# A layer with gated linear attention, a linear recurrence and feed-forward network

A Trainium2 kernel in raw Bass, and a series of changes to it. Each change is traced through the code, then its result is given.

Weights pass through two slots of `w_raw` as numbered units: ACT rounds each into `w_hi` (`w_rounded`), DVE forms the remainder `w_lo` (`w_split`), and PE sums three products of high and low parts and raises `unit_done`. PE accumulates in `pp[0]` to `pp[3]`, each 1024 float32 columns; two of them take the projections by unit parity while `pp[2]` and `pp[3]` hold the attention, gate and branch products. The attention runs 4 heads of 8 chunk pairs with a running state in `s_raw`, after which come the recurrence over `LGROUPS` groups, the merge of both branches, the output product and the feed-forward network. Each engine follows its own instruction stream, and counting semaphores order the streams against each other. Where an engine reuses its own data, it also waits for its own earlier increments, for example through `Order.after`.

## The inputs

The reference program's inputs, by name, type and shape:

~~~text
x: float32 [1, 1024, 1024]
attn_norm: float32 [1, 1024]
w_in: float32 [1, 1024, 7824]
gla_wf2: float32 [1, 16, 512]
gla_bf2: float32 [1, 512]
gla_onorm: float32 [1, 256]
gla_wo: float32 [1, 1024, 1024]
lru_conv_w: float32 [1, 4, 1344]
lru_conv_b: float32 [1, 1344]
lru_wa: float32 [1, 8, 168, 168]
lru_ba: float32 [1, 1344]
lru_wx: float32 [1, 8, 168, 168]
lru_bx: float32 [1, 1344]
lru_a_param: float32 [1, 1344]
lru_wo: float32 [1, 1344, 1024]
w_out: float32 [1, 1024, 1024]
ffn_norm: float32 [1, 1024]
ffn_wup: float32 [1, 1024, 6144]
ffn_conv_w: float32 [1, 3, 6144]
ffn_conv_b: float32 [1, 6144]
ffn_wdown: float32 [1, 3072, 1024]
final_norm: float32 [1024]
~~~

## The kernel

This version passes the check below. Parts that the changes do not touch are left out, as marked.

~~~python
from contextlib import ExitStack
import concourse.bass as bass
from concourse import mybir
F32 = mybir.dt.float32
F32R = mybir.dt.float32r
ALU = mybir.AluOpType
ACT = mybir.ActivationFunctionType
P = 128
D = 1024
S = 1024
KD = D // P
HALF = 512
EPS = 1e-6
HEADS, DK, DV, CHUNK = 4, 128, 256, 64
RANK = 16
PAIRS = S // P
GATE_NORM = 16.0
LW = 1344
BW = LW // 8
LT = 112
LTILES = LW // LT
LGROUPS = LTILES // 3
FF = 3 * D
FT = FF // P
C_Q = 0
C_K = C_Q + HEADS * DK
C_V = C_K + HEADS * DK
C_G = C_V + HEADS * DV
C_F = C_G + HEADS * DV
C_LX = C_F + RANK
C_LG = C_LX + LW
C_GA = C_LG + LW
C_GB = C_GA + D
U_F = 0
U_QKV0 = 1
U_HEAD = U_QKV0 + 4
U_G3 = U_HEAD + 6 * (HEADS - 1)
U_YA = U_G3 + 2
U_LRU = U_YA + 2 * KD
U_GB = U_LRU + 8 * LGROUPS
U_YB = U_GB + KD
U_OUT = U_YB + 2 * KD
U_UP = U_OUT + 2 * KD
U_DN = U_UP + 2 * FT
U_END = U_DN + 2 * FT
A_NORM, A_BF2, A_ONORM, A_FNORM, A_FB, A_W2 = 0, 8, 12, 14, 22, 70
N_A = A_W2 + 2 * FT
N_B = 4 * FT
L_W, L_B, L_BA, L_BX, L_AP = 0, 4 * LTILES, 5 * LTILES, 6 * LTILES, 7 * LTILES
N_L = 8 * LTILES
class Unit:
    def __init__(self, const, per=0, i=None, extra=(0, 0), apart=(0, 0)):
        self.const, self.per, self.i, self.extra, self.apart = const, per, i, extra, apart
    def __add__(self, n):
        return Unit(self.const + n, self.per, self.i, self.extra, self.apart)
    def value(self, const, per):
        return const if self.i is None else self.i * per + const
    def slot(self):
        return self.const % 2
    def done(self, n=1):
        return self.value(self.const + n, self.per)
    def loaded(self):
        return self.value(16 * (self.const // 2 + 1 + 3 * self.extra[0]), 8 * self.per + 48 * self.extra[1])
    def ps(self, n=0):
        return self.value(self.const // 2 + n - self.apart[0], self.per // 2 - self.apart[1])
def lru_unit(g, r):
    return Unit(U_LRU + r, 8, g, extra=(int(r >= 6), 1), apart=(int(r >= 8), 1))
def gb_uses(slot):
    return sum(1 for u in range(U_YB) if u % 2 == slot) - LGROUPS
def late_unit(const, per=0, i=None, apart=LGROUPS):
    return Unit(const, per, i, extra=(LGROUPS, 0), apart=(apart, 0))
class Order:
    def __init__(self, eng, sem):
        self.eng, self.sem, self.base, self.n = eng, sem, 0, 0
    def after(self, ins):
        ins.then_inc(self.sem, 1)
        self.n += 1
        self.eng.wait_ge(self.sem, self.base + self.n)
    def enter(self, i, per):
        self.saved = (self.base, self.n, per)
        self.base, self.n = i * per + (self.base + self.n), 0
    def leave(self, times):
        base, n, per = self.saved
        assert self.n == per, (self.n, per)
        self.base, self.n = base + n + per * times, 0
def build(nc, x, attn_norm, w_in, gla_wf2, gla_bf2, gla_onorm, gla_wo, lru_conv_w, lru_conv_b,
# ... lines 87 to 90 left out
    with ctx:
        def sb(name, shape, dt=F32, scope=ctx):
            return scope.enter_context(nc.sbuf_tensor(name, shape, dt))
        def sem(name):
            return ctx.enter_context(nc.semaphore(name))
# ... lines 96 to 203 left out
        pp = [ctx.enter_context(nc.psum_tensor(f"pp{i}", [P, 1024], F32)) for i in range(4)]
        at_ps, o_ps = pp[2][:, 0:P], pp[2][:, HALF:HALF + DV]
        tr_ps, ds_ps = pp[3][:, 0:P + DV], pp[3][:, HALF:2 * HALF]
        m_dram = nc.dram_tensor("m_scratch", [P, KD, S], F32, kind="Internal").ap()
        x2_dram = nc.dram_tensor("x2_scratch", [P, KD, S], F32, kind="Internal").ap()
# ... lines 209 to 289 left out
        def gla_q(t, p, c):
            return t[:, p * 256 + c * P:p * 256 + (c + 1) * P]
        def gla_q_tokens(t, p):
            return t[:, p * 256:p * 256 + 384].rearrange("a (c x) -> a c x", x=192)[:, :, 0:CHUNK]
        def q_chunks(t, c):
            return t[:, 0:PAIRS * 256].rearrange("a (p x) -> a p x", x=256)[
                :, :, c * 192:c * 192 + CHUNK]
        def chunks(t, c):
            return t[:, :].rearrange("a (p x) -> a p x", x=P)[:, :, c * CHUNK:(c + 1) * CHUNK]
        def f32(ap):
            return ap.bitcast(F32)
        def cols(src, c0, n):
            return src[0].rearrange("(k p) e -> p k e", p=P)[:, :, ds(c0, n)]
        @block.sync
        def _(sp):
# ... lines 305 to 317 left out
            def load(u, src, rows=P, shape=None):
                if u.const >= 2:
                    sp.wait_ge(w_split, u.done(-1))
                    sp.sem_inc(slots_freed, 1)
                else:
# ... lines 323 to 327 left out
            def load_cols(u, w, c0, n=P):
                load(u, cols(w, c0, n), shape=(KD, n))
# ... lines 330 to 335 left out
            def load_g(u, h):
                load_cols(u, w_in, h * DV + C_G)
                load_cols(u + 1, w_in, h * DV + (C_G + P))
# ... lines 339 to 384 left out
        def _(pool):
# ... lines 386 to 390 left out
            nc.gpsimd.affine_select(out=ident[:, :], in_=ident[:, :], compare_op=ALU.not_equal, fill=1.0,
                                    base=0, pattern=[[-1, P]], channel_multiplier=1).then_inc(setup, 1)
            nc.gpsimd.affine_select(out=causal[:, :], in_=causal[:, :], compare_op=ALU.is_ge, fill=0.0,
                                    base=0, pattern=[[1, P]], channel_multiplier=-1).then_inc(setup, 1)
            pool.wait_ge(setup, 6)
            nc.gpsimd.memset(causal[0:CHUNK, CHUNK:P], 0.0).then_inc(setup, 1)
# ... lines 397 to 400 left out
            with pool.Fori(0, LGROUPS) as g:
                for r in (6, 7):
                    u = lru_unit(g, r)
                    pool.wait_ge(w_split, u.done(-1))
                    pool.sem_inc(gate_slots_freed, 1)
                    nc.gpsimd.memset(w_raw[:, u.slot(), :], 0.0).then_inc(zeroed, 1)
# ... lines 407 to 423 left out
        def _(act):
            order = Order(act, act_order)
            fn = nc.scalar.activation
            def round_unit(u):
                act.wait_ge(w_loaded[u.slot()], u.loaded())
                if u.const >= 2:
                    act.wait_ge(unit_done, u.done(-1))
                fn(w_hi[:, u.slot(), :], w_raw[:, u.slot(), :], ACT.Copy).then_inc(w_rounded, 1)
            def rsqrt_seed(n0, n1, nth):
                act.wait_ge(ms_ready, nth)
                order.after(fn(rs[:, n0:n1], ms[:, n0:n1], ACT.Ln))
                fn(rs[:, n0:n1], rs[:, n0:n1], ACT.Exp, scale=-0.5).then_inc(rs0_ready, 1)
            def round_transposed(dst, xr, t, nth):
                act.wait_ge(xr_ready, nth)
                fn(dst[:, :, t * P:(t + 1) * P], xr[:, t % 2, :].rearrange("p (k c) -> p k c", c=P),
                   ACT.Copy).then_inc(xr_rounded, 1)
# ... lines 440 to 443 left out
            for t in range(KD):
                act.wait_ge(x_loaded[t], 16)
                fn(h_lo[:, t, :], x_in[:, t, :], ACT.Square, accum_out=sumsq[:, t:t + 1]).then_inc(squared, 1)
                if t % 4 == 3:
                    rsqrt_seed(t - 3, t + 1, t // 4 + 1)
            round_unit(Unit(U_F))
            for t in range(KD):
                round_transposed(h_hi, xr1, t, t + 1)
            round_unit(Unit(U_QKV0))
            def gla_gate(u, h, d):
                act.wait_ge(unit_done, (u + d).done())
                act.wait_ge(og_ready, h * 2)
                fn(sg[:, d, :], pp[(u + d).slot()][:, :], ACT.Tanh, scale=0.5).then_inc(g_tanh, 1)
            def gla_qkv(u, h, final):
                act.wait_ge(z_ready, h + 1)
                fn(g1[:, :], pp[2][:, :], ACT.Abs, bias=vec_a[:, ds(h + A_BF2, 1)]).then_inc(z_abs, 1)
                act.wait_ge(z_abs, h + 1)
                order.after(fn(g1[:, :], g1[:, :], ACT.Exp, scale=-1.0))
                fn(g1[:, :], g1[:, :], ACT.Ln, bias=1.0).then_inc(sp_ready, 1)
                round_unit(u + 1)
                if final:
                    rsqrt_seed(0, PAIRS, h + 2)
                act.wait_ge(cum_ready, h + 1)
                fn(g1[:, :], cum[:, :], ACT.Exp, scale=1.0 / GATE_NORM).then_inc(gates_ready, 1)
                fn(g2[:, :], cum[:, :], ACT.Exp, scale=-1.0 / GATE_NORM).then_inc(gates_ready, 1)
                fn(decay[:, :], cum[:, CHUNK - 1:S:CHUNK], ACT.Exp, scale=1.0 / GATE_NORM)
                act.wait_ge(bdiff_ready, h + 1)
                fn(ks[:, :], ks[:, :], ACT.Exp, scale=1.0 / GATE_NORM).then_inc(gates_ready, 1)
                act.wait_ge(ps_free[u.slot()], u.ps(1))
                fn(q_chunks(q_hi, 0), chunks(g1, 0), ACT.Copy)
                fn(q_chunks(q_hi, 1), chunks(g1, 1), ACT.Copy).then_inc(qk_rounded, 1)
                round_unit(u + 2)
                act.wait_ge(ps_free[(u + 1).slot()], (u + 1).ps(1))
                fn(k_hi[:, :], g2[:, :], ACT.Copy).then_inc(qk_rounded, 1)
                round_unit(u + 3)
                for d in range(2):
                    v = u + (2 + d)
                    act.wait_ge(unit_done, v.done())
                    if d == 0 and final:
                        act.wait_ge(oT_ready, h * 2)
                    fn(vo[:, :, d * P:(d + 1) * P], pp[v.slot()][:, :].rearrange("p (n c) -> p n c", c=P),
                       ACT.Copy).then_inc(ps_free[v.slot()], 1)
                    if d == 0:
                        round_unit(u + 4)
            def gla_steps(u, h):
                for p in range(PAIRS):
                    n = h * PAIRS + p
                    if p % 4 == 0:
                        round_unit(u + (1 + p // 4))
                    act.wait_ge(tr_ready, n + 1)
                    act.wait_ge(o_ready, n)
                    fn(kt_hi[0:CHUNK, 0, :], tr_ps[0:CHUNK, 0:P], ACT.Copy)
                    fn(kt_hi[CHUNK:P, 1, :], tr_ps[CHUNK:P, 0:P], ACT.Copy)
                    fn(v_hi[:, :], tr_ps[:, P:], ACT.Copy).then_inc(kv_rounded, 1)
                    act.wait_ge(at_masked, n + 1)
                    fn(at_hi[:, :], at_raw[:, :], ACT.Copy).then_inc(at_rounded, 1)
                    if p == 5:
                        gla_gate(u, h, 0)
                    act.wait_ge(s_updated, n * 2 + 1)
                    fn(s_hi[:, 1, :], s_raw[:, :], ACT.Copy).then_inc(s_rounded, 1)
                    act.wait_ge(o_ready, n + 1)
                    order.after(fn(vo[:, p, :], o_ps, ACT.Copy))
                    fn(squares[:, :], vo[:, p, :], ACT.Square, accum_out=sumsq[:, p:p + 1]).then_inc(o_stored, 1)
                    act.wait_ge(s_updated, n * 2 + 2)
                    fn(s_hi[:, 0, :], s_raw[:, :], ACT.Copy).then_inc(s_rounded, 1)
                gla_gate(u, h, 1)
            gla_qkv(Unit(U_QKV0), 0, False)
# ... lines 511 to 516 left out
            rsqrt_seed(0, PAIRS, 2 + HEADS)
            act.wait_ge(og_ready, 2 * HEADS)
            for k in range(KD):
                fn(og_hi[:, k, :], og_raw[:, k, :], ACT.Copy).then_inc(og_rounded, 1)
            with act.Fori(0, KD) as c:
                u = Unit(U_YA, 2, c)
                round_unit(u + 1)
                act.wait_ge(unit_done, u.done())
                act.wait_ge(ps_free[(u + 1).slot()], (u + 1).ps())
                fn(t_a[:, :], pp[u.slot()][:, :], ACT.Tanh, scale=0.5).then_inc(ps_free[u.slot()], 1)
                round_unit(u + 2)
            act.wait_ge(m_stored, 16 * KD)
            with act.Fori(0, LGROUPS) as g:
                order.enter(g, 3)
                for r in range(6):
                    round_unit(lru_unit(g, r + 1))
                    if r >= 3:
                        u = lru_unit(g, r)
                        act.wait_ge(unit_done, u.done())
                        fn(hl[:, ds(g * 3 + (r - 3), 1), :].rearrange("p a s -> p (a s)"),
                           pp[u.slot()][0:LT, :], ACT.Gelu_apprx_tanh).then_inc(ps_free[u.slot()], 1)
                round_unit(lru_unit(g, 7))
                act.wait_ge(xc_split, g * 3 + 1)
                for o in range(3):
                    if o == 2:
# ... lines 542 to 556 left out
            with act.Fori(0, KD // 2) as c:
                for r in range(2):
                    u = late_unit(U_GB + r, 2, c)
                    round_unit(u + 1)
                    act.wait_ge(unit_done, u.done())
                    fn(t_b[:, ds(c * 2 + r, 1), :].rearrange("p a s -> p (a s)"), pp[u.slot()][:, :],
                       ACT.Tanh, scale=0.5).then_inc(ps_free[u.slot()], 1)
# ... lines 564 to 573 left out
            def contract(raw, a_hi, nk, u0, scale, ready, nth, last):
                for half in range(2):
                    def step(kk, r, more=True):
                        k = kk * 2 + r
                        u = late_unit(u0 + half * nk + r, 2, kk) if not isinstance(kk, int) else \
                            late_unit(u0 + half * nk + 2 * kk + r)
                        if half == 0:
                            act.wait_ge(ready, k + 1)
                        act.wait_ge(unit_done, u.done(-1))
                        fn(a_hi[:, u.slot(), :], raw[:, ds(k, 1), half * HALF:(half + 1) * HALF].rearrange(
                            "p a s -> p (a s)"), ACT.Copy, scale=scale).then_inc(a_rounded, 1)
                        if more:
                            round_unit(u + 1)
                    end = nk // 2 - (1 if last and half else 0)
                    with act.Fori(0, end) as kk:
                        step(kk, 0)
                        step(kk, 1)
                    if last and half:
                        step(end, 0)
                        step(end, 1, more=False)
            contract(m, ao_hi, KD, U_OUT, 0.5, m_ready, 0, False)
            for t in range(KD):
                act.wait_ge(acc_stored, t + 1)
                act.wait_ge(squared, KD + t)
                fn(yb[:, :], x2[:, t, :], ACT.Square, accum_out=sumsq[:, t:t + 1]).then_inc(squared, 1)
                if t % 4 == 3:
                    rsqrt_seed(t - 3, t + 1, 2 + HEADS + t // 4 + 1)
            for t in range(KD):
                round_transposed(g_hi, xr2, t, KD + t + 1)
            act.wait_ge(x2_saved, 16 * KD)
            with act.Fori(0, FT) as j:
                u = late_unit(U_UP, 2, j, apart=LGROUPS + 2 * KD)
                round_unit(u + 1)
                act.wait_ge(unit_done, u.done())
                act.wait_ge(hid_ready, j)
                fn(ug[:, :], pp[u.slot()][:, :], ACT.Identity, scale=vec_a[:, ds(j + A_W2, 1)],
                   bias=vec_a[:, ds(j + A_FB, 1)]).then_inc(u_first, 1)
                round_unit(u + 2)
                act.wait_ge(ps_free[u.slot()], u.ps(1))
                fn(ug[:, :], ug[:, :], ACT.Gelu_apprx_tanh).then_inc(u_gelu, 1)
                v = u + 1
                act.wait_ge(unit_done, v.done())
                fn(uv[:, :], pp[v.slot()][:, :], ACT.Identity, scale=vec_a[:, ds(j + (A_W2 + FT), 1)],
                   bias=vec_a[:, ds(j + (A_FB + FT), 1)]).then_inc(u_first, 1)
            contract(hid, ad_hi, FT, U_DN, 1.0, hid_ready, 2 * KD, True)
            for t in range(KD):
                act.wait_ge(acc_stored, KD + t + 1)
                act.wait_ge(squared, 2 * KD + t)
                fn(junk[:, :], y[:, t, :], ACT.Square, accum_out=sumsq[:, t:t + 1]).then_inc(squared, 1)
                if t % 4 == 3:
                    rsqrt_seed(t - 3, t + 1, 4 + HEADS + t // 4 + 1)
        @block.vector
        def _(dve):
            order = Order(dve, dve_order)
            after = order.after
            ts, tt, stt = nc.vector.tensor_scalar, nc.vector.tensor_tensor, nc.vector.scalar_tensor_tensor
            copy = nc.vector.tensor_copy
            def split_unit(u):
                dve.wait_ge(w_rounded, u.done())
                tt(w_lo[:, u.slot(), :], w_raw[:, u.slot(), :], f32(w_hi[:, u.slot(), :]),
                   ALU.subtract).then_inc(w_split, 1)
            def rsqrt(n0, n1, width, sums, nth):
                dve.wait_ge(*sums)
# ... lines 637 to 643 left out
            def norm_transposed(src, xn, xr, gain0, dst_hi, dst_lo, base):
                gain = vec_a[:, gain0:gain0 + KD].unsqueeze(2).broadcast_to([P, KD, P])
                def scale(t):
                    if t >= 2:
                        dve.wait_ge(xT_ready, base + t - 1)
                    ts(xn[:, t % 2, :], src[:, t, :], rs[:, t:t + 1], None, ALU.mult).then_inc(xn_ready, 1)
                scale(0)
                scale(1)
                for t in range(KD):
                    dve.wait_ge(xT_ready, base + t + 1)
                    tt(xr[:, t % 2, :].rearrange("p (k c) -> p k c", c=P),
                       pp[t % 4][:, :].rearrange("p (k c) -> p k c", c=P), gain, ALU.mult).then_inc(xr_ready, 1)
                    if t + 2 < KD:
                        scale(t + 2)
                    dve.wait_ge(xr_ready, base + t + 1)
                    dve.wait_ge(xr_rounded, base + t + 1)
                    tt(dst_lo[:, :, t * P:(t + 1) * P], xr[:, t % 2, :].rearrange("p (k c) -> p k c", c=P),
                       f32(dst_hi[:, :, t * P:(t + 1) * P]), ALU.subtract).then_inc(xT_split, 1)
                dve.wait_ge(xT_split, base + KD)
            dve.wait_ge(vecs_T, 3)
            copy(vec_a[:, :], pp[0][:, 0:N_A]).then_inc(vecs, 1)
            copy(vec_b[:, :], pp[1][:, 0:N_B]).then_inc(vecs, 1)
            copy(vec_l[:, :], pp[2][0:LT, 0:N_L]).then_inc(vecs, 1)
            dve.wait_ge(vecs, 3)
            ts(onorm_half[:, :], vec_a[:, A_ONORM:A_FNORM], 0.5, None, ALU.mult)
            ts(half_b[:, :], vec_l[:, L_BA:L_AP], 0.5, None, ALU.mult)
            e, s, z, poly = (soft[:, n, :] for n in range(4))
            dve.wait_ge(soft_e, 1)
# ... lines 672 to 699 left out
            def gla_qkv(u, h, final):
                bias = vec_a[:, ds(h + A_BF2, 1)]
                dve.wait_ge(z_abs, h + 1)
                ts(cum[:, :], pp[2][:, :], bias, 0.0, ALU.add, ALU.min).then_inc(z_free, 1)
                dve.wait_ge(z_free, h + 1)
                dve.wait_ge(sp_ready, h + 1)
                after(tt(cum[:, :], cum[:, :], g1[:, :], ALU.subtract))
                for n in range(S // CHUNK):
                    part = cum[:, n * CHUNK:(n + 1) * CHUNK]
                    scan = nc.vector.tensor_tensor_scan(part, ones[:, :], part, 0.0, ALU.mult, ALU.add)
                scan.then_inc(cum_ready, 1)
                dve.wait_ge(cum_ready, h + 1)
                by_chunk = cum[:, :].rearrange("p (n c) -> p n c", c=CHUNK)
                tt(ks[:, :].rearrange("p (n c) -> p n c", c=CHUNK),
                   by_chunk[:, :, CHUNK - 1:CHUNK].broadcast_to([P, S // CHUNK, CHUNK]), by_chunk,
                   ALU.subtract).then_inc(bdiff_ready, 1)
                split_unit(u + 1)
                if final:
                    rsqrt(0, PAIRS, DV, (o_stored, h * PAIRS), h + 2)
                    tt(vo[:, :, :], vo[:, :, :], rs[:, :].unsqueeze(2).broadcast_to([P, PAIRS, DV]),
                       ALU.mult).then_inc(on_ready, 1)
                dve.wait_ge(gates_ready, h * 3 + 1)
                dve.wait_ge(unit_done, u.done())
                stt(g1[:, :], pp[u.slot()][:, :], DK ** -0.5, g1[:, :], ALU.mult, ALU.mult).then_inc(ps_free[u.slot()], 1)
                dve.wait_ge(qk_rounded, h * 2 + 1)
                for c in range(2):
                    tt(q_chunks(q_lo, c), chunks(g1, c), f32(q_chunks(q_hi, c)), ALU.subtract)
                split_unit(u + 2)
                k = u + 1
                dve.wait_ge(gates_ready, h * 3 + 3)
                dve.wait_ge(unit_done, k.done())
                tt(g2[:, :], pp[k.slot()][:, :], g2[:, :], ALU.mult)
                tt(ks[:, :], pp[k.slot()][:, :], ks[:, :], ALU.mult).then_inc(ps_free[k.slot()], 1)
                dve.wait_ge(qk_rounded, h * 2 + 2)
                tt(k_lo[:, :], g2[:, :], f32(k_hi[:, :]), ALU.subtract).then_inc(qk_split, 1)
                split_unit(u + 3)
                if final:
                    gla_final(h - 1)
                split_unit(u + 4)
            def gla_final(h):
                for d, ps in ((0, pp[3]), (1, pp[2])):
                    dve.wait_ge(oT_ready, h * 2 + (d + 1))
                    stt(og_raw[:, ds(h * 2 + d, 1), :].rearrange("p a s -> p (a s)"), ps[:, :],
                        onorm_half[:, d:d + 1], sg[:, d, :], ALU.mult, ALU.mult).then_inc(og_ready, 1)
            def gla_gate(u, h, d):
                dve.wait_ge(g_tanh, h * 2 + (d + 1))
                stt(sg[:, d, :], sg[:, d, :], 1.0, pp[(u + d).slot()][:, :], ALU.add,
                    ALU.mult).then_inc(ps_free[(u + d).slot()], 1)
            def gla_steps(u, h, more=True):
                dve.wait_ge(o_ready, h * PAIRS)
                dve.wait_ge(s_rounded, h * (2 * PAIRS))
                nc.vector.memset(s_raw[:, :], 0.0)
                nc.vector.memset(f32(s_hi[:, 0, :]), 0.0)
                nc.vector.memset(f32(s_lo[:, 0, :]), 0.0).then_inc(s_cleared, 1)
                dve.wait_ge(s_cleared, h + 1)
                for p in range(PAIRS):
                    n = h * PAIRS + p
                    if p % 4 == 0:
                        split_unit(u + (1 + p // 4))
                    if p == 4 and more:
                        forget_weights(h + 1)
                    dve.wait_ge(kv_rounded, n + 1)
                    for c in range(2):
                        rows = slice(c * CHUNK, (c + 1) * CHUNK)
                        tt(kt_lo[rows, c, :], tr_ps[rows, 0:P], f32(kt_hi[rows, c, :]), ALU.subtract)
                    dve.wait_ge(at_ready, n + 1)
                    tt(v_lo[:, :], tr_ps[:, P:], f32(v_hi[:, :]), ALU.subtract).then_inc(kv_split, 1)
                    nc.vector.copy_predicated(at_raw[:, :], causal[:, :].bitcast(mybir.dt.uint32),
                                              at_ps).then_inc(at_masked, 1)
                    dve.wait_ge(at_rounded, n + 1)
                    tt(at_lo[:, :], at_raw[:, :], f32(at_hi[:, :]), ALU.subtract).then_inc(at_split, 1)
                    if p == 5:
                        gla_gate(u, h, 0)
                    dve.wait_ge(ds_ready, n + 1)
                    for c in range(2):
                        slot = 1 - c
                        stt(s_raw[:, :], s_raw[:, :], decay[:, 2 * p + c:2 * p + c + 1],
                            ds_ps[:, c * DV:(c + 1) * DV], ALU.mult, ALU.add).then_inc(s_updated, 1)
                        dve.wait_ge(s_updated, n * 2 + (c + 1))
                        dve.wait_ge(s_rounded, n * 2 + (c + 1))
                        tt(s_lo[:, slot, :], s_raw[:, :], f32(s_hi[:, slot, :]), ALU.subtract).then_inc(s_split, 1)
                gla_gate(u, h, 1)
            nc.vector.memset(at_raw[:, :], 0.0)
# ... lines 783 to 793 left out
            gla_final(HEADS - 1)
            dve.wait_ge(og_ready, 2 * HEADS)
            for k in range(KD):
                dve.wait_ge(og_rounded, k + 1)
                tt(og_lo[:, k, :], og_raw[:, k, :], f32(og_hi[:, k, :]), ALU.subtract).then_inc(og_split, 1)
            with dve.Fori(0, KD) as c:
# ... lines 800 to 803 left out
                dve.wait_ge(ps_free[u.slot()], u.ps(1))
                dve.wait_ge(unit_done, wo.done())
                stt(m_a[:, ds(c, 1), :].rearrange("p a s -> p (a s)"), t_a[:, :], 1.0,
                    pp[wo.slot()][:, :], ALU.add, ALU.mult).then_inc(ps_free[wo.slot()], 1)
            dve.wait_ge(m_stored, 16 * KD)
            with dve.Fori(0, LGROUPS) as g:
                order.enter(g, 3 * 4 + 3 * 8)
                for r in range(7):
                    split_unit(lru_unit(g, r + 1))
                    if r < 3:
                        u = lru_unit(g, r)
                        ps = pp[u.slot()]
                        def col(at):
                            return vec_l[:, ds(g * 3 + (at + r), 1)]
                        dve.wait_ge(unit_done, u.done())
                        dve.wait_ge(xc_split, g * 3 + r)
                        after(ts(conv[:, :], ps[0:LT, :], col(L_W + 3 * LTILES), col(L_B), ALU.mult, ALU.add))
                        after(stt(conv[:, 1:], ps[0:LT, :S - 1], col(L_W + 2 * LTILES), conv[:, 1:], ALU.mult, ALU.add))
                        after(stt(conv[:, 2:], ps[0:LT, :S - 2], col(L_W + LTILES), conv[:, 2:], ALU.mult, ALU.add))
                        stt(conv[:, 3:], ps[0:LT, :S - 3], col(L_W), conv[:, 3:], ALU.mult,
                            ALU.add).then_inc(ps_free[u.slot()], 1)
                        dve.wait_ge(ps_free[u.slot()], u.ps(1))
                        after(copy(xc_hi[:, r, :], conv[:, :]))
                        tt(xc_lo[:, r, :], conv[:, :], f32(xc_hi[:, r, :]), ALU.subtract).then_inc(xc_split, 1)
                for o in range(3):
                    A, B, C = la[:, o, :], lb[:, o, :], lc[:, o, :]
# ... lines 830 to 852 left out
            def branch_b(i, n, u):
                c = i * 2 + n
                dve.wait_ge(unit_done, u.done())
                stt(yb[:, :], t_b[:, ds(c, 1), :].rearrange("p a s -> p (a s)"), 1.0, pp[2 + n][:, :],
                    ALU.add, ALU.mult).then_inc(yb_free[n], 1)
                dve.wait_ge(yb_free[n], i + 1)
                merged = m[:, ds(c, 1), :].rearrange("p a s -> p (a s)")
                tt(merged, merged, yb[:, :], ALU.add).then_inc(m_ready, 1)
                dve.wait_ge(m_ready, c + 1)
# ... lines 862 to 873 left out
            def contract(raw, a_hi, a_lo, nk, u0, scale, nth, last, residual, stored):
                for half in range(2):
                    def split_act(kk, r):
                        k = kk * 2 + r
                        slot = (u0 + r) % 2
                        dve.wait_ge(a_rounded, k + (nth + half * nk + 1))
                        stt(a_lo[:, slot, :], raw[:, ds(k, 1), half * HALF:(half + 1) * HALF].rearrange(
                            "p a s -> p (a s)"), scale, f32(a_hi[:, slot, :]), ALU.mult,
                            ALU.subtract).then_inc(a_split, 1)
                    def unit(kk, r):
                        return late_unit(u0 + half * nk + 2 * kk + r) if isinstance(kk, int) else \
                            late_unit(u0 + half * nk + r, 2, kk)
                    def store(t0):
                        for t in range(4):
                            dve.wait_ge(unit_done, u0 + (t0 // 4 + 1) * nk)
                            tt(residual[:, t0 + t, :], pp[t][:, :], residual[:, t0 + t, :],
                               ALU.add).then_inc(acc_stored, 1)
                    split_act(0, 0)
                    if half:
                        store(0)
                    split_unit(unit(0, 1))
                    split_act(0, 1)
                    split_unit(unit(0, 2))
                    end = nk // 2 - (1 if last and half else 0)
                    with dve.Fori(1, end) as kk:
                        for r in range(2):
                            split_act(kk, r)
                            split_unit(unit(kk, r + 1))
                    if last and half:
                        split_act(end, 0)
                        split_unit(unit(end, 1))
                        split_act(end, 1)
                    if not half:
                        dve.wait_ge(*stored)
                store(4)
                dve.wait_ge(acc_stored, nth // (2 * KD) * KD + KD)
# ... lines 910 to 914 left out
            with dve.Fori(0, FT) as j:
# ... lines 916 to 927 left out
                tt(hid[:, ds(j, 1), :].rearrange("p a s -> p (a s)"), ug[:, :], uv[:, :],
                   ALU.mult).then_inc(hid_ready, 1)
            order.leave(FT)
            contract(hid, ad_hi, ad_lo, FT, U_DN, 1.0, 2 * KD, True, y, (x2_loaded, 32))
# ... lines 932 to 937 left out
        def _(pe):
            mm = nc.tensor.matmul
            def split_product(dst, s_hi_, s_lo_, m_hi_, m_lo_, start, stop):
                mm(dst, s_hi_, m_hi_, start=start, stop=False)
                mm(dst, s_hi_, m_lo_, start=False, stop=False)
                return mm(dst, s_lo_, m_hi_, start=False, stop=stop)
            def weights(u, k, n=P, rows=P):
                return (w_hi[0:rows, u.slot(), k * n:(k + 1) * n], w_lo[0:rows, u.slot(), k * n:(k + 1) * n])
            def begin(u):
                pe.wait_ge(w_split, u.done())
                if not (u.i is None and u.ps() == 0):
                    pe.wait_ge(ps_free[u.slot()], u.ps())
            def project(u, a_hi, a_lo, n=P, parts=range(8), wait_k=None):
                if 0 in parts:
                    begin(u)
                for part in parts:
                    half, k0 = part // 4, 2 * (part % 4)
                    for k in (k0, k0 + 1):
                        if wait_k and half == 0:
                            pe.wait_ge(wait_k, k + 1)
                        tok = slice(half * HALF, (half + 1) * HALF)
                        last = split_product(pp[u.slot()][0:n, tok], *weights(u, k, n), a_hi[:, k, tok],
                                             a_lo[:, k, tok], k == 0, k == KD - 1)
                if 7 in parts:
                    last.then_inc(unit_done, 1)
            def transpose_tiles(xn, base, free):
                for t in range(KD):
                    pe.wait_ge(xn_ready, base + t + 1)
                    if t >= 4:
                        pe.wait_ge(xr_ready, base + t - 3)
                    elif free:
                        pe.wait_ge(*free)
                    for k in range(KD):
                        last = nc.tensor.transpose(pp[t % 4][:, k * P:(k + 1) * P],
# ... lines 972 to 978 left out
            transpose_tiles(xn1, 0, (vecs, 3))
            pe.wait_ge(xT_split, KD)
            project(Unit(U_F), h_hi, h_lo)
            def gla_qkv(u, h, final):
                pe.wait_ge(wf_ready, h + 1)
                if final:
                    pe.wait_ge(o_stored, h * PAIRS)
                else:
                    pe.wait_ge(ps_free[0], 1)
                for half in range(2):
                    tok = slice(half * HALF, (half + 1) * HALF)
                    last = split_product(pp[2][:, tok], wf_hi[:, :], wf_lo[:, :], f_hi[:, tok], f_lo[:, tok],
                                         True, True)
                last.then_inc(z_ready, 1)
                project(u, h_hi, h_lo)
                project(u + 1, h_hi, h_lo)
                if final:
                    gla_final(h - 1)
                project(u + 2, h_hi, h_lo)
                project(u + 3, h_hi, h_lo)
            def gla_final(h):
                pe.wait_ge(on_ready, h + 1)
                pe.wait_ge(s_updated, (h + 1) * (2 * PAIRS))
                for d, ps in ((0, pp[3]), (1, pp[2])):
                    for p in range(PAIRS):
                        last = nc.tensor.transpose(ps[:, p * P:(p + 1) * P], vo[:, p, d * P:(d + 1) * P], ident[:, :])
                    last.then_inc(oT_ready, 1)
            def gla_steps(u, h):
                pe.wait_ge(qk_split, h + 1)
                for v in (0, 1):
                    w = u + (v - 2)
                    pe.wait_ge(ps_free[w.slot()], w.ps(1))
                pe.wait_ge(og_ready, h * 2)
                pe.wait_ge(z_free, h + 1)
                for p in range(PAIRS):
                    n = h * PAIRS + p
                    tok = slice(p * P, (p + 1) * P)
                    pe.wait_ge(kv_split, n)
                    nc.tensor.transpose(tr_ps[:, 0:P], ks[:, tok], ident[:, :])
                    nc.tensor.transpose(tr_ps[:, P:2 * P], vo[:, p, 0:P], ident[:, :])
                    nc.tensor.transpose(tr_ps[:, 2 * P:], vo[:, p, P:], ident[:, :]).then_inc(tr_ready, 1)
                    pe.wait_ge(at_masked, n)
                    split_product(at_ps, k_hi[:, tok], k_lo[:, tok], gla_q_tokens(q_hi, p), gla_q_tokens(q_lo, p),
                                  True, True).then_inc(at_ready, 1)
                    g = u + p // 4
                    project(g, h_hi, h_lo, parts=[2 * (p % 4)])
                    pe.wait_ge(kv_split, n + 1)
                    pe.wait_ge(s_updated, n * 2)
                    for c in range(2):
                        last = split_product(ds_ps[:, c * DV:(c + 1) * DV], kt_hi[:, c, :], kt_lo[:, c, :],
                                             v_hi[:, :], v_lo[:, :], True, True)
                    last.then_inc(ds_ready, 1)
                    project(g, h_hi, h_lo, parts=[2 * (p % 4) + 1])
                    if p == 0:
                        pe.wait_ge(s_cleared, h + 1)
                    pe.wait_ge(o_stored, n)
                    pe.wait_ge(at_split, n + 1)
                    split_product(o_ps, at_hi[:, :], at_lo[:, :], v_hi[:, :], v_lo[:, :], True, False)
                    pe.wait_ge(s_split, n * 2)
                    split_product(o_ps, gla_q(q_hi, p, 0), gla_q(q_lo, p, 0), s_hi[:, 0, :], s_lo[:, 0, :], False, False)
                    pe.wait_ge(s_split, n * 2 + 1)
                    split_product(o_ps, gla_q(q_hi, p, 1), gla_q(q_lo, p, 1), s_hi[:, 1, :], s_lo[:, 1, :],
                                  False, True).then_inc(o_ready, 1)
            gla_qkv(Unit(U_QKV0), 0, False)
            with pe.Fori(0, HEADS - 1) as h:
                gla_steps(Unit(U_HEAD, 6, h), h)
                gla_qkv(Unit(U_HEAD + 2, 6, h), h + 1, True)
            gla_steps(Unit(U_G3), HEADS - 1)
            gla_final(HEADS - 1)
            with pe.Fori(0, KD) as c:
                u = Unit(U_YA, 2, c)
                project(u, h_hi, h_lo)
                project(u + 1, og_hi, og_lo, wait_k=og_split)
            with pe.Fori(0, LGROUPS) as g:
                for r in range(6):
                    project(lru_unit(g, r), h_hi, h_lo, n=LT)
                wa, wx = lru_unit(g, 6), lru_unit(g, 7)
                pe.wait_ge(w_split, wx.done())
                pe.wait_ge(xc_split, g * 3 + 3)
                for o in range(3):
                    tiles = range(max(0, o - 1), min(2, o + 1) + 1)
                    for u, ps, ready, free in ((wa, pp[2], ra_ready, ra_free), (wx, pp[3], rx_ready, rx_free)):
                        pe.wait_ge(free, g * 3 + o)
                        for half in range(2):
                            tok = slice(half * HALF, (half + 1) * HALF)
                            for k in tiles:
                                c0 = k * 3 * LT + o * LT
                                last = split_product(
                                    ps[0:LT, tok], w_hi[0:LT, u.slot(), c0:c0 + LT], w_lo[0:LT, u.slot(), c0:c0 + LT],
                                    xc_hi[:, k, tok], xc_lo[:, k, tok], k == tiles[0], k == tiles[-1])
                        last.then_inc(ready, 1)
                pe.wait_ge(ra_ready, g * 3 + 3)
                pe.sem_inc(unit_done, 1)
                pe.wait_ge(rx_ready, g * 3 + 3)
                pe.sem_inc(unit_done, 1)
            with pe.Fori(0, KD // 2) as c:
                for r in range(2):
                    project(late_unit(U_GB + r, 2, c), h_hi, h_lo)
            pe.wait_ge(rx_free, LTILES)
            with pe.Fori(0, KD // 2) as c:
                for n in range(2):
                    pe.wait_ge(yb_free[n], c)
                    for r in range(2):
                        u = late_unit(U_YB + 2 * n + r, 4, c)
                        pe.wait_ge(w_split, u.done())
                        for k in range(6):
                            pe.wait_ge(hl_split, 6 * r + k + 1)
                            for half in range(2):
                                tok = slice(half * HALF, (half + 1) * HALF)
                                last = split_product(pp[2 + n][:, tok], *weights(u, k, P, LT), hl_hi[:, 6 * r + k, tok],
                                                     hl_lo[:, 6 * r + k, tok], r + k == 0, r == 1 and k == 5)
                        last.then_inc(unit_done, 1)
            def contract(a_hi, a_lo, nk, u0, nth, free):
                for half in range(2):
                    def step(kk, r, first=False, final=False):
                        u = late_unit(u0 + half * nk + 2 * kk + r) if isinstance(kk, int) else \
                            late_unit(u0 + half * nk + r, 2, kk)
                        pe.wait_ge(w_split, u.done())
                        pe.wait_ge(a_split, kk * 2 + (nth + half * nk + r + 1))
                        for t in range(4):
                            if first and half:
                                pe.wait_ge(acc_stored, nth // (2 * KD) * KD + t + 1)
                            elif first:
                                for wait in free[t]:
                                    pe.wait_ge(*wait)
                            tok = slice(t * P, (t + 1) * P)
                            for c in range(2):
                                col = slice(c * HALF, (c + 1) * HALF)
                                last = split_product(
                                    pp[t][:, col], a_hi[:, u.slot(), tok], a_lo[:, u.slot(), tok],
                                    w_hi[:, u.slot(), col], w_lo[:, u.slot(), col], first, final)
                        last.then_inc(unit_done, 1)
                    step(0, 0, first=True)
                    step(0, 1)
                    with pe.Fori(1, nk // 2 - 1) as kk:
                        step(kk, 0)
                        step(kk, 1)
                    step(nk // 2 - 1, 0)
                    step(nk // 2 - 1, 1, final=True)
            contract(ao_hi, ao_lo, KD, U_OUT, 0,
                     [[(ps_free[0], gb_uses(0))], [(ps_free[1], gb_uses(1))], [(yb_free[0], 4)], [(yb_free[1], 4)]])
            transpose_tiles(xn2, KD, (acc_stored, KD))
            pe.wait_ge(xT_split, 2 * KD)
            with pe.Fori(0, FT) as j:
                for n in range(2):
# ... lines 1124 to 1127 left out
_INS = ["x", "attn_norm", "w_in", "gla_wf2", "gla_bf2", "gla_onorm", "gla_wo", "lru_conv_w", "lru_conv_b",
        "lru_wa", "lru_ba", "lru_wx", "lru_bx", "lru_a_param", "lru_wo", "w_out", "ffn_norm", "ffn_wup",
        "ffn_conv_w", "ffn_conv_b", "ffn_wdown", "final_norm"]
def kernel(**inputs):
# ... lines 1132 to 1137 left out
    for name in _INS:
        a = _np.ascontiguousarray(inputs[name])
        arrays[f"in_{name}_dram"] = a
        args.append(nc.dram_tensor(f"in_{name}_dram", a.shape, _mybir.dt.from_np(a.dtype), kind="ExternalInput").ap())
    out = nc.dram_tensor("out_dram", (1, S, D), _mybir.dt.float32, kind="ExternalOutput").ap()
# ... lines 1143 to 1146 left out
~~~

## The check

Each version is built for the chip and then run in the instruction-level simulator with its race detector on. The run must end, and the outputs must be finite and agree with the reference within bounds. A version can fail by a data race (a PSUM bank conflict among them), a semaphore race, a deadlock, NaN or inf, wrong values, a read of memory that it has not written, or a refusal by the build. The simulator fills memory that was never written with NaN and refuses most reads of bytes that still belong to an earlier tile.

## Change 1, to the kernel above

This one passes the check and is taken as given; a later change starts from it.

~~~diff
--- before.py
+++ after.py
@@ -65,6 +65,9 @@
         return self.value(self.const // 2 + n - self.apart[0], self.per // 2 - self.apart[1])
 def lru_unit(g, r):
     return Unit(U_LRU + r, 8, g, extra=(int(r >= 6), 1), apart=(int(r >= 8), 1))
+def ffn_unit(j):
+    apart = LGROUPS + 2 * KD
+    return late_unit(U_UP + 2 * j, apart=apart) if isinstance(j, int) else late_unit(U_UP, 2, j, apart=apart)
 def gb_uses(slot):
     return sum(1 for u in range(U_YB) if u % 2 == slot) - LGROUPS
 def late_unit(const, per=0, i=None, apart=LGROUPS):
@@ -452,7 +455,6 @@
             round_unit(Unit(U_QKV0))
             def gla_gate(u, h, d):
                 act.wait_ge(unit_done, (u + d).done())
-                act.wait_ge(og_ready, h * 2)
                 fn(sg[:, d, :], pp[(u + d).slot()][:, :], ACT.Tanh, scale=0.5).then_inc(g_tanh, 1)
             def gla_qkv(u, h, final):
                 act.wait_ge(z_ready, h + 1)
@@ -491,7 +493,8 @@
                     if p % 4 == 0:
                         round_unit(u + (1 + p // 4))
                     act.wait_ge(tr_ready, n + 1)
-                    act.wait_ge(o_ready, n)
+                    if p:
+                        act.wait_ge(o_ready, n)
                     fn(kt_hi[0:CHUNK, 0, :], tr_ps[0:CHUNK, 0:P], ACT.Copy)
                     fn(kt_hi[CHUNK:P, 1, :], tr_ps[CHUNK:P, 0:P], ACT.Copy)
                     fn(v_hi[:, :], tr_ps[:, P:], ACT.Copy).then_inc(kv_rounded, 1)
@@ -601,11 +604,12 @@
             for t in range(KD):
                 round_transposed(g_hi, xr2, t, KD + t + 1)
             act.wait_ge(x2_saved, 16 * KD)
-            with act.Fori(0, FT) as j:
-                u = late_unit(U_UP, 2, j, apart=LGROUPS + 2 * KD)
+            def ffn_tile(j):
+                u = ffn_unit(j)
                 round_unit(u + 1)
                 act.wait_ge(unit_done, u.done())
-                act.wait_ge(hid_ready, j)
+                if not isinstance(j, int):
+                    act.wait_ge(hid_ready, j)
                 fn(ug[:, :], pp[u.slot()][:, :], ACT.Identity, scale=vec_a[:, ds(j + A_W2, 1)],
                    bias=vec_a[:, ds(j + A_FB, 1)]).then_inc(u_first, 1)
                 round_unit(u + 2)
@@ -615,6 +619,9 @@
                 act.wait_ge(unit_done, v.done())
                 fn(uv[:, :], pp[v.slot()][:, :], ACT.Identity, scale=vec_a[:, ds(j + (A_W2 + FT), 1)],
                    bias=vec_a[:, ds(j + (A_FB + FT), 1)]).then_inc(u_first, 1)
+            ffn_tile(0)
+            with act.Fori(1, FT) as j:
+                ffn_tile(j)
             contract(hid, ad_hi, FT, U_DN, 1.0, hid_ready, 2 * KD, True)
             for t in range(KD):
                 act.wait_ge(acc_stored, KD + t + 1)
@@ -746,8 +753,6 @@
                 stt(sg[:, d, :], sg[:, d, :], 1.0, pp[(u + d).slot()][:, :], ALU.add,
                     ALU.mult).then_inc(ps_free[(u + d).slot()], 1)
             def gla_steps(u, h, more=True):
-                dve.wait_ge(o_ready, h * PAIRS)
-                dve.wait_ge(s_rounded, h * (2 * PAIRS))
                 nc.vector.memset(s_raw[:, :], 0.0)
                 nc.vector.memset(f32(s_hi[:, 0, :]), 0.0)
                 nc.vector.memset(f32(s_lo[:, 0, :]), 0.0).then_inc(s_cleared, 1)
@@ -816,7 +821,8 @@
                         def col(at):
                             return vec_l[:, ds(g * 3 + (at + r), 1)]
                         dve.wait_ge(unit_done, u.done())
-                        dve.wait_ge(xc_split, g * 3 + r)
+                        if r:
+                            dve.wait_ge(xc_split, g * 3 + r)
                         after(ts(conv[:, :], ps[0:LT, :], col(L_W + 3 * LTILES), col(L_B), ALU.mult, ALU.add))
                         after(stt(conv[:, 1:], ps[0:LT, :S - 1], col(L_W + 2 * LTILES), conv[:, 1:], ALU.mult, ALU.add))
                         after(stt(conv[:, 2:], ps[0:LT, :S - 2], col(L_W + LTILES), conv[:, 2:], ALU.mult, ALU.add))
@@ -1008,16 +1014,18 @@
                 for v in (0, 1):
                     w = u + (v - 2)
                     pe.wait_ge(ps_free[w.slot()], w.ps(1))
-                pe.wait_ge(og_ready, h * 2)
                 pe.wait_ge(z_free, h + 1)
+                pe.wait_ge(w_split, u.done())
                 for p in range(PAIRS):
                     n = h * PAIRS + p
                     tok = slice(p * P, (p + 1) * P)
-                    pe.wait_ge(kv_split, n)
+                    if p:
+                        pe.wait_ge(kv_split, n)
                     nc.tensor.transpose(tr_ps[:, 0:P], ks[:, tok], ident[:, :])
                     nc.tensor.transpose(tr_ps[:, P:2 * P], vo[:, p, 0:P], ident[:, :])
                     nc.tensor.transpose(tr_ps[:, 2 * P:], vo[:, p, P:], ident[:, :]).then_inc(tr_ready, 1)
-                    pe.wait_ge(at_masked, n)
+                    if p:
+                        pe.wait_ge(at_masked, n)
                     split_product(at_ps, k_hi[:, tok], k_lo[:, tok], gla_q_tokens(q_hi, p), gla_q_tokens(q_lo, p),
                                   True, True).then_inc(at_ready, 1)
                     g = u + p // 4
@@ -1058,7 +1066,8 @@
                 for o in range(3):
                     tiles = range(max(0, o - 1), min(2, o + 1) + 1)
                     for u, ps, ready, free in ((wa, pp[2], ra_ready, ra_free), (wx, pp[3], rx_ready, rx_free)):
-                        pe.wait_ge(free, g * 3 + o)
+                        if o:
+                            pe.wait_ge(free, g * 3 + o)
                         for half in range(2):
                             tok = slice(half * HALF, (half + 1) * HALF)
                             for k in tiles:
@@ -1077,7 +1086,6 @@
             pe.wait_ge(rx_free, LTILES)
             with pe.Fori(0, KD // 2) as c:
                 for n in range(2):
-                    pe.wait_ge(yb_free[n], c)
                     for r in range(2):
                         u = late_unit(U_YB + 2 * n + r, 4, c)
                         pe.wait_ge(w_split, u.done())
~~~

## Change 2, to the kernel above

~~~diff
--- before.py
+++ after.py
@@ -594,7 +594,6 @@
             contract(m, ao_hi, KD, U_OUT, 0.5, m_ready, 0, False)
             for t in range(KD):
                 act.wait_ge(acc_stored, t + 1)
-                act.wait_ge(squared, KD + t)
                 fn(yb[:, :], x2[:, t, :], ACT.Square, accum_out=sumsq[:, t:t + 1]).then_inc(squared, 1)
                 if t % 4 == 3:
                     rsqrt_seed(t - 3, t + 1, 2 + HEADS + t // 4 + 1)
@@ -618,7 +617,6 @@
             contract(hid, ad_hi, FT, U_DN, 1.0, hid_ready, 2 * KD, True)
             for t in range(KD):
                 act.wait_ge(acc_stored, KD + t + 1)
-                act.wait_ge(squared, 2 * KD + t)
                 fn(junk[:, :], y[:, t, :], ACT.Square, accum_out=sumsq[:, t:t + 1]).then_inc(squared, 1)
                 if t % 4 == 3:
                     rsqrt_seed(t - 3, t + 1, 4 + HEADS + t // 4 + 1)
~~~

The change removes ACT's `squared` waits from the two final loops that square `x2` and `y` into `sumsq`. Two things are to be checked: whether successive ACT writes of `yb`, and likewise of `junk`, are ordered without a completion wait between them, and whether `acc_stored` and the earlier waits cover every other access to `yb`, `junk` and `sumsq`.

Each trip of the `x2` loop runs `fn(yb[:, :], x2[:, t, :], ACT.Square, ...)`, so trips 0 and 1 both write all 1024 columns of `yb`. Between them ACT now waits only for `acc_stored` to reach 2. DVE raises that count in `store`, whose own wait is on `unit_done`, a count of PE's units. Neither depends on trip 0's Square, and `rsqrt_seed` with its `order.after` comes first at t = 3. No semaphore therefore reports trip 0's completion before trip 1 writes `yb`, and the race detector finds two unordered writes. Both outputs are scratch and ScalarE's queue is strict FIFO, so a chip would not be harmed; the detector's rule is what breaks.

The earlier accesses of `yb` are ordered. `branch_b` raises `m_ready` on the `tt` that reads `yb`, and ACT's `contract` waits for all 8 counts. Each trip has its own column of `sumsq`. The `junk` loop has the same fault, but ACT reaches it only after the feed-forward loop and the second `contract`, so `yb` is met first.

Verdict: it fails with a data race.

Result: the version failed with a data race.

~~~text
RaceCondition: Single-core race (core 0)
WRITE(yb) without proper synchronization with prior op WRITE(yb) which is Activation instruction #569, but this WRITE is only synchronized with Activation instructions through #565.
Prior Instruction I-1512 : ACT Activation wait:S[acc_stored]>=1 out=[dt.float32@yb_set:[[1024, 128], [1, 1024]], dt.float32@sumsq_set:[[8, 128], [1, 1]]] in=[dt.float32@x2_set:[[8192, 128], [1, 1024]], 0, 1, 0] func=ActivationFunctionType.Square  update:S[squared]++1
Current Instruction I-1514 : ACT Activation wait:S[acc_stored]>=2 out=[dt.float32@yb_set:[[1024, 128], [1, 1024]], dt.float32@sumsq_set+1:[[8, 128], [1, 1]]] in=[dt.float32@x2_set+1024:[[8192, 128], [1, 1024]], 0, 1, 0] func=ActivationFunctionType.Square  update:S[squared]++1
~~~

## Change 3, on top of change 1

~~~diff
--- before.py
+++ after.py
@@ -455,6 +455,7 @@
             round_unit(Unit(U_QKV0))
             def gla_gate(u, h, d):
                 act.wait_ge(unit_done, (u + d).done())
+                act.wait_ge(og_ready, h * 2)
                 fn(sg[:, d, :], pp[(u + d).slot()][:, :], ACT.Tanh, scale=0.5).then_inc(g_tanh, 1)
             def gla_qkv(u, h, final):
                 act.wait_ge(z_ready, h + 1)
@@ -493,8 +494,7 @@
                     if p % 4 == 0:
                         round_unit(u + (1 + p // 4))
                     act.wait_ge(tr_ready, n + 1)
-                    if p:
-                        act.wait_ge(o_ready, n)
+                    act.wait_ge(o_ready, n)
                     fn(kt_hi[0:CHUNK, 0, :], tr_ps[0:CHUNK, 0:P], ACT.Copy)
                     fn(kt_hi[CHUNK:P, 1, :], tr_ps[CHUNK:P, 0:P], ACT.Copy)
                     fn(v_hi[:, :], tr_ps[:, P:], ACT.Copy).then_inc(kv_rounded, 1)
@@ -1031,18 +1031,21 @@
                     g = u + p // 4
                     project(g, h_hi, h_lo, parts=[2 * (p % 4)])
                     pe.wait_ge(kv_split, n + 1)
-                    pe.wait_ge(s_updated, n * 2)
+                    if p:
+                        pe.wait_ge(s_updated, n * 2)
                     for c in range(2):
                         last = split_product(ds_ps[:, c * DV:(c + 1) * DV], kt_hi[:, c, :], kt_lo[:, c, :],
                                              v_hi[:, :], v_lo[:, :], True, True)
                     last.then_inc(ds_ready, 1)
                     project(g, h_hi, h_lo, parts=[2 * (p % 4) + 1])
-                    if p == 0:
-                        pe.wait_ge(s_cleared, h + 1)
-                    pe.wait_ge(o_stored, n)
+                    if p:
+                        pe.wait_ge(o_stored, n)
                     pe.wait_ge(at_split, n + 1)
                     split_product(o_ps, at_hi[:, :], at_lo[:, :], v_hi[:, :], v_lo[:, :], True, False)
-                    pe.wait_ge(s_split, n * 2)
+                    if p:
+                        pe.wait_ge(s_split, n * 2)
+                    else:
+                        pe.wait_ge(s_cleared, h + 1)
                     split_product(o_ps, gla_q(q_hi, p, 0), gla_q(q_lo, p, 0), s_hi[:, 0, :], s_lo[:, 0, :], False, False)
                     pe.wait_ge(s_split, n * 2 + 1)
                     split_product(o_ps, gla_q(q_hi, p, 1), gla_q(q_lo, p, 1), s_hi[:, 1, :], s_lo[:, 1, :],
@@ -1066,8 +1069,7 @@
                 for o in range(3):
                     tiles = range(max(0, o - 1), min(2, o + 1) + 1)
                     for u, ps, ready, free in ((wa, pp[2], ra_ready, ra_free), (wx, pp[3], rx_ready, rx_free)):
-                        if o:
-                            pe.wait_ge(free, g * 3 + o)
+                        pe.wait_ge(free, g * 3 + o)
                         for half in range(2):
                             tok = slice(half * HALF, (half + 1) * HALF)
                             for k in tiles:
@@ -1086,6 +1088,7 @@
             pe.wait_ge(rx_free, LTILES)
             with pe.Fori(0, KD // 2) as c:
                 for n in range(2):
+                    pe.wait_ge(yb_free[n], c)
                     for r in range(2):
                         u = late_unit(U_YB + 2 * n + r, 4, c)
                         pe.wait_ge(w_split, u.done())
~~~

The change restores several waits on ACT and PE, limits PE's `s_updated`, `o_stored` and `s_split` waits in `gla_steps` to `p > 0`, and moves the `s_cleared` wait later. Two things are to be checked: whether at `p == 0` the remaining waits order PE's writes of `ds_ps` and `o_ps` after all earlier reads, and whether `s_cleared` alone covers slot 0 of `s_hi` and `s_lo`.

At `p == 0` of head h, n is 8h, so the skipped counts are `s_updated` 16h and `o_stored` 8h. For h > 0 PE has already met both in `gla_qkv`: it waits on `o_stored` at `h * PAIRS`, and `gla_final(h - 1)` waits on `s_updated` at 16h. For h = 0 both are zero, and `pe.wait_ge(xT_split, KD)` covered the norm's reads. `z_free` follows the `ts` that reads `pp[2]`, which itself waited for ACT's Abs. DVE's `gla_final` reads stand before `split_unit(u + 4)`, whose `w_split` PE awaits before the pairs; the Trainium skill's PSUM page calls VectorE's queue strict FIFO. No earlier read is open.

DVE writes `s_lo` slot 0 at c = 1 of the previous head's last pair, after `s_rounded` 16h for ACT's copy. The three memsets follow, the third raising `s_cleared`, so h + 1 covers `s_split` 16h and both zeroed slots. The `at_hi` product before the moved wait reads neither. ACT rewrites slot 0 only after `o_ready` n + 1, and DVE's `s_lo` write waits for that copy.

Verdict: it passes the check.

Result: the version passed the check.

## Change 4, to the kernel above

~~~diff
--- before.py
+++ after.py
@@ -594,7 +594,6 @@
             contract(m, ao_hi, KD, U_OUT, 0.5, m_ready, 0, False)
             for t in range(KD):
                 act.wait_ge(acc_stored, t + 1)
-                act.wait_ge(squared, KD + t)
                 fn(yb[:, :], x2[:, t, :], ACT.Square, accum_out=sumsq[:, t:t + 1]).then_inc(squared, 1)
                 if t % 4 == 3:
                     rsqrt_seed(t - 3, t + 1, 2 + HEADS + t // 4 + 1)
@@ -816,7 +815,6 @@
                         def col(at):
                             return vec_l[:, ds(g * 3 + (at + r), 1)]
                         dve.wait_ge(unit_done, u.done())
-                        dve.wait_ge(xc_split, g * 3 + r)
                         after(ts(conv[:, :], ps[0:LT, :], col(L_W + 3 * LTILES), col(L_B), ALU.mult, ALU.add))
                         after(stt(conv[:, 1:], ps[0:LT, :S - 1], col(L_W + 2 * LTILES), conv[:, 1:], ALU.mult, ALU.add))
                         after(stt(conv[:, 2:], ps[0:LT, :S - 2], col(L_W + LTILES), conv[:, 2:], ALU.mult, ALU.add))
~~~

The change removes ACT's `squared` wait from the loop that squares `x2` into `yb`, and DVE's `xc_split` wait before each `conv` computation. Two things are to be checked: whether successive ACT writes of `yb` are ordered without a completion wait between them, and whether DVE's read of `conv` for `xc_lo` is ordered before the next tile's `ts` overwrites `conv`.

ACT's `x2` loop writes the whole of `yb` in every trip. Between trips 0 and 1 only `acc_stored` is awaited, which DVE's `store` raises after a wait on `unit_done`. Neither depends on the earlier Square, so the two writes are unordered. DVE's `contract`, which holds `store`, stands after `dve.Fori(0, LGROUPS)`, so the recurrence loop is reached first.

There, at r = 0, `tt(xc_lo[:, r, :], conv[:, :], ...)` is the last reader of `conv` and raises `xc_split`. At r = 1 DVE waits for `w_rounded` of `lru_unit(g, 2)`, for which ACT needs only that unit's load and `lru_unit(g, 0)` done, and for `unit_done` of `lru_unit(g, 1)`. That projection uses the other PSUM slot and a `w_split` raised before `conv` was touched. The waits on `ps_free` and `dve_order` reach the `copy`, not the `tt`.

So `ts(conv[:, :], ...)` writes `conv` with nothing reporting that the `tt` has read it, a data race. On a chip VectorE's strict FIFO puts `split_unit`'s whole `tt` between them; what breaks is the detector's rule.

Verdict: it fails with a data race.

Result: the version failed with a data race.

~~~text
RaceCondition: Single-core race (core 0)
WRITE(conv) without proper synchronization with prior op READ(conv) which is DVE instruction #581, but this WRITE is only synchronized with DVE instructions through #580.
Prior Instruction I-2581 : DVE TensorTensor wait:S[dve_order]>=R[DVE_tmp_2578] out=[dt.float32r@xc_lo_set:[[3072, 112], [1, 1024]]] in=[dt.float32@conv_set:[[1024, 112], [1, 1024]], dt.float32@xc_hi_set:[[3072, 112], [1, 1024]]] op=AluOpType.subtract  update:S[xc_split]++1
[cut]
~~~
